# A change to a kernel

A Trainium2 kernel in raw Bass. Each change is traced through the code before it is run; then its result is given, and at the end why.

## The inputs

From the reference program:

~~~python
D_MODEL = 1024
BATCH = 1
SEQ = 512
DEPTH = 1
DEC_BATCH = 8
DEC_SEQ = 4
PAST_LEN = 4096
PAGE_SIZE = 128
N_META = 16
MIX_WIDTH = D_MODEL
GDN_WIDTH = MIX_WIDTH // 2
CONF_WIDTH = MIX_WIDTH - GDN_WIDTH
GDN_HEAD_DIM = 128
GDN_HEADS = GDN_WIDTH // GDN_HEAD_DIM
GDN_CONV = 4
GDN_CHUNK = 64
QKV_WIDTH = 3 * GDN_WIDTH
CONF_CONV = 31
IN_WIDTH = QKV_WIDTH + GDN_WIDTH + 2 * GDN_HEADS + 2 * CONF_WIDTH
N_KEYS = 128
N_EXPERTS = N_KEYS * N_KEYS
PEER_HEADS = 8
PEER_KEY_DIM = 128
PEER_TOPK = 16
PEER_BLOCK = 128
DT_MIN = 0.001
DT_MAX = 0.1
EPS = 1e-6
kernel_name = 'gdn_conformer_peer_hybrid_step'
_drawn_inputs = setup_inputs
def setup_inputs(seed: int = 0) -> dict:
    key = jax.random.key(seed)
    ks = jax.random.split(key, 24)
    f32 = jnp.float32
    def nrm(k, shape, scale):
        return scale * jax.random.normal(k, shape, f32)
    dt = jnp.exp(jax.random.uniform(ks[7], (DEPTH, GDN_HEADS), f32, math.log(DT_MIN), math.log(DT_MAX)))
    return {
        'x_prompt': nrm(ks[0], (BATCH, SEQ, D_MODEL), 1.0),
        'x_sample': nrm(ks[1], (DEC_BATCH, DEC_SEQ, D_MODEL), 1.0),
        'state_gdn': nrm(ks[2], (DEPTH, DEC_BATCH, GDN_HEADS, GDN_HEAD_DIM, GDN_HEAD_DIM), 0.05),
        'state_qkv_conv': nrm(ks[3], (DEPTH, DEC_BATCH, GDN_CONV - 1, QKV_WIDTH), 1.0),
        'state_conf_conv': nrm(ks[4], (DEPTH, DEC_BATCH, CONF_CONV - 1, CONF_WIDTH), 1.0),
        'meta_tokens': nrm(ks[5], (N_META, D_MODEL), 1.0),
        'norm_mix_w': 1.0 + nrm(ks[6], (DEPTH, D_MODEL), 0.02),
        'w_in': nrm(ks[8], (DEPTH, D_MODEL, IN_WIDTH), D_MODEL ** -0.5),
        'conv_qkv_w': nrm(ks[9], (DEPTH, GDN_CONV, QKV_WIDTH), GDN_CONV ** -0.5),
        'a_log': jnp.log(jax.random.uniform(ks[10], (DEPTH, GDN_HEADS), f32, 1.0, 16.0)),
        'dt_bias': dt + jnp.log(-jnp.expm1(-dt)),
        'gdn_norm_w': 1.0 + nrm(ks[11], (DEPTH, GDN_HEAD_DIM), 0.02),
        'conf_dw_w': nrm(ks[12], (DEPTH, CONF_CONV, CONF_WIDTH), CONF_CONV ** -0.5),
        'conf_dw_b': nrm(ks[13], (DEPTH, CONF_WIDTH), 0.02),
        'conf_ln_w': 1.0 + nrm(ks[14], (DEPTH, CONF_WIDTH), 0.02),
        'conf_ln_b': nrm(ks[15], (DEPTH, CONF_WIDTH), 0.02),
        'w_out': nrm(ks[16], (DEPTH, MIX_WIDTH, D_MODEL), MIX_WIDTH ** -0.5),
        'norm_ffn_w': 1.0 + nrm(ks[17], (DEPTH, D_MODEL), 0.02),
        'w_query': nrm(ks[18], (DEPTH, D_MODEL, PEER_HEADS * 2 * PEER_KEY_DIM), D_MODEL ** -0.5),
        'sub_keys': nrm(ks[19], (DEPTH, PEER_HEADS, 2, N_KEYS, PEER_KEY_DIM), PEER_KEY_DIM ** -0.5),
        'expert_u': nrm(ks[20], (DEPTH, N_EXPERTS, D_MODEL), D_MODEL ** -0.5),
        'expert_v': nrm(ks[21], (DEPTH, N_EXPERTS, D_MODEL), PEER_HEADS ** -0.5),
        'final_norm_w': 1.0 + nrm(ks[22], (D_MODEL,), 0.02),
    }
def setup_inputs(seed=0):
    import zlib
    import numpy as np
    out = dict(_drawn_inputs(seed))
    spreads = {}
    factors = {'gdn_norm_w': 36.311,
     'conf_ln_w': 29.482,
     'conf_ln_b': 30.477,
     'final_norm_w': 22.467,
     'norm_ffn_w': 16.386}
    for name, (base, spread) in spreads.items():
        noise = np.random.default_rng([zlib.crc32(name.encode()), seed]).standard_normal(out[name].shape)
        drawn = base * np.exp(spread * noise) if base else spread * noise
        out[name] = jnp.asarray(drawn.astype(out[name].dtype))
    for name, factor in factors.items():
        out[name] = (out[name] * factor).astype(out[name].dtype)
    return out
~~~

## The kernel

This version passes the check below. Parts that the changes do not touch are left out, as marked.

~~~python
from contextlib import ExitStack
import numpy as np
import concourse.bass as bass
from concourse import mybir
F32 = mybir.dt.float32
F32R = mybir.dt.float32r
U32 = mybir.dt.uint32
BF16 = mybir.dt.bfloat16
ALU = mybir.AluOpType
ACT = mybir.ActivationFunctionType
AX = mybir.AxisListType
P = 128
D = 1024
KT = D // P
META, SEQ, NSEQ, STEPS = 16, 512, 8, 4
TP = META + SEQ
TS = NSEQ * STEPS
NT = TP + TS
TB = 112
NTB = NT // TB
HALF = NT // 2
HEADS, DH = 4, 128
QC, CC = 4, 31
QKV, GW, CW = 1536, 512, 512
NQ, NG = QKV // P, CW // P
INW = QKV + GW + 2 * HEADS + 2 * CW
QEXT = (QC - 1) + TP
QSEG = (QC - 1) + STEPS
CEXT = (CC - 1) + TP
CSEG = (CC - 1) + STEPS
# ... lines 31 to 36 left out
CHUNKS = [(0, 128), (128, 128), (256, 128), (384, 128), (512, 16), (TP, TS)]
# ... lines 38 to 82 left out
class Steps:
    def __init__(self, sem, counts):
        self.sem, self.counts, self.n = sem, counts, 0
    def op(self, ins, *name):
        ins.then_inc(self.sem, 1)
        self.n += 1
        if name:
            self.counts[name] = self.n
        return ins
    def now(self, eng):
        if self.n:
            eng.wait_ge(self.sem, self.n)
    def wait(self, eng, *name):
        eng.wait_ge(self.sem, self.counts.get(name, 1))
def linear_blocks():
    z0, ab0 = QKV, QKV + GW
    v0 = ab0 + 2 * HEADS
    blocks = [("ab", 0, [("in", ab0, P)])]
    blocks += [("qkv", i, [("in", WB * i, WB)]) for i in range(QKV // WB)]
    glu = [("glu", c, [("in", v0 + P * c, P), ("in", v0 + CW + P * c, P)]) for c in range(NG)]
    z = [("z", i, [("in", z0 + WB * i, WB)]) for i in range(GW // WB)]
    blocks[1:1] = [glu[0]]
    blocks += [glu[1], z[0], z[1], glu[3], glu[2]]
    blocks += [("out", i, [("out", WB * i, WB)]) for i in range(D // WB)]
    blocks += [("query", i, [("query", WB * i, WB)]) for i in range(2 * PH * KD // WB)]
# ... lines 108 to 114 stand in the diff
def build(nc, ins, outs, counts):
    (x_prompt, x_sample, state_gdn, state_qkv, state_conf, meta, norm_mix_w, w_in, conv_qkv_w, a_log,
     dt_bias, gdn_norm_w, conf_dw_w, conf_dw_b, conf_ln_w, conf_ln_b, w_out, norm_ffn_w, w_query,
     sub_keys, expert_uT, expert_u, expert_v, final_norm_w) = ins
    (y_prompt, y_sample, gdn_prompt, qkv_prompt, conf_prompt, gdn_sample, qkv_sample, conf_sample) = outs
    WEIGHTS = {"in": w_in[0].rearrange("(k p) n -> p k n", p=P),
               "out": w_out[0].rearrange("(k p) n -> p k n", p=P),
               "query": w_query[0].rearrange("(k p) n -> p k n", p=P)}
    h2_dram = nc.dram_tensor("h2_dram", (NTP, P, D), F32, kind="Internal").ap()
    gate_dram = nc.dram_tensor("gate_dram", (P, NK // GE, NGB, GE, GB), F32, kind="Internal").ap()
    act_dram = nc.dram_tensor("act_dram", (NK // 2, P, 2, TD), F32, kind="Internal").ap()
    ctx = ExitStack()
    with ctx:
        def at(name, shape, dt, word):
            return nc.alloc_sbuf_tensor_at(name, shape, dt, offset=base + 4 * word)
        base = -(-nc.sbuf_base // 64) * 64
        room = (nc.sbuf_top - base) // 4
        used = {"all": 0}
        def place(name, shape, dt=F32, region="all"):
            words = int(np.prod(shape[1:])) * mybir.dt.size(dt) // 4
            words = -(-words // 8) * 8
            t = at(name, shape, dt, used[region])
            used[region] += words
            assert used[region] <= room
            return t
# ... lines 140 to 149 left out
        seq_of = place("seq_of", [TS, NSEQ])
        ones = place("ones", [P, P])
        iota = place("iota", [P, P])
        cols = place("cols", [P, 61])
        dwcols = place("dwcols", [P, CC * NG])
        w_wrow = used["all"]
        wrow = place("wrow", [P, D])
        w_xT = used["all"]
        xT = place("xT", [P, 2, KT, NT], F32R)
        WR = place("WR", [P, 2, 2, KT, WB], F32R)
        RAW = place("RAW", [P, 4, KT, WB])
        late = used["all"]
        raws = late - 4 * KT * WB
        used["x"] = used["m"] = used["p"] = used["n"] = late
        h = place("h", [P, NTP, D], region="n")
        xn = place("xn", [P, 2, D], region="n")
        sq = place("sq", [P, D], region="n")
        ss = place("ss", [P, 3 * 8], region="n")
        xnS = at("xnS", [P, D], F32, room - D)
        acc = at("acc", [P, D], F32, room - D)
        qext = place("qext", [P, 2, QEXT + NSEQ * QSEG], region="m")
        w_g = used["m"]
        used["m"] += -(-(CEXT + NSEQ * CSEG) // 8) * 8
        gext = [at(f"gext{i}", [P, CEXT + NSEQ * CSEG], F32, w)
                for i, w in enumerate((w_g, w_wrow, raws + 3 * KT * WB, raws + 3 * KT * WB + D))]
        gate = place("gate", [P, NT], region="m")
        qkvT = place("qkvT", [P, NQ, NT], region="m")
        cT = place("cT", [P, NG, NT], region="m")
        abT = at("abT", [2 * HEADS, NT], F32, used["m"] - NT)
        zT = place("zT", [P, HEADS, NT], region="m")
# ... lines 180 to 186 stand in the diff
        WQ = place("WQ", [P, HEADS, NSEQ, 2 * STEPS], region="m")
        gls = place("gls", [P, NSEQ, HEADS], region="m")
# ... lines 189 to 194 stand in the diff
        sqkv = place("sqkv", [NSEQ * (QC - 1), QKV], region="c")
        scT = place("scT", [P, NG, NSEQ * (CC - 1)], region="c")
        used["d"] = gdn0
        used["d1"] = w_xT
        def delta_set(i, region):
            B = {}
            for name, shape in (("KH", [P, HEADS, DH]), ("KHT", [P, HEADS, P]), ("KE", [P, HEADS, DH]),
                                ("RA", [P, HEADS, 2, DH]), ("RB", [P, HEADS, 2, DH])):
                B[name] = place(f"{name}_{i}", shape, region=region)
            B["M"] = [place(f"M{m}_{i}", [P, HEADS, P], region=region) for m in range(8)]
            B["AT"] = place(f"AT_{i}", [P, HEADS, P], region=region)
            B["VN"] = place(f"VN_{i}", [P, HEADS, DH], region=region)
            return B
        SETS = [delta_set(0, "d"), delta_set(1, "d1")]
        assert used["d1"] <= w_xT + 2 * KT * NT
        m0 = gdn0 + 512 * 7
        OS = at("OS", [P, 2, HEADS, DH], F32, late)
        idx = place("idx", [P, PAIRS], U32, region="p")
        sdot = place("sdot", [P, PAIRS], region="p")
        coef = place("coef", [P, PAIRS], region="p")
        gsum = place("gsum", [P, NTP, PH], region="p")
        fs = place("fs", [P, 24], region="p")
        pick = place("pick", [P, NTP, 3, PAIRS], region="p")
        w_rowg = used["p"]
        rowg = place("rowg", [P, 4, D], region="p")
# ... lines 220 to 232 left out
        eqx = at("eqx", [P, 2 * PH, 2 * NT], BF16, w_xT)
        eqa = eqx[:, :, 0:TOPK * TOPK].rearrange("p c (a r) -> p c a r", r=TOPK)
        sel = at("sel", [P, 2 * PH, TOPK // 2, TOPK], BF16, w_wrow)
# ... lines 236 to 238 left out
        stepb = at("stepb", [P, 2 * PH, TOPK, 2], BF16, w_tri)
        topa = at("topa", [P, PH, 2, TOPK], U32, w_tri + 2 * P)
# ... lines 241 to 243 left out
        SS = [at(f"SS{i}", [P, NSEQ, DH], F32, raws + KT * WB + 1024 * i) for i in range(HEADS)]
        CN = at("CN", [TB, 2, CW], F32, raws + 3 * KT * WB)
        lnst = at("lnst", [TB, NTB, 6 + 2 + 2], F32, late + 1088)
        sqb = [at(f"sqb{i}", [P, NT], F32, m0 + 512 + 1024 * i) for i in range(2)]
        RA2 = at("RA2", [P, 3 * CW], F32, raws)
        KTM = at("KTM", [TS, NSEQ * DH], F32, gdn0 + 512 * 3)
        ONB = [at(f"ONB{i}", [P, HEADS, DH], F32, raws + 3 * KT * WB + D + 512 * i) for i in range(2)]
        RA3 = at("RA3", [CC - 1 + TS, CW], F32, late + 1176 + 832)
        keysrow = at("keysrow", [P, 2 * PH, KD], F32, used["n"])
        wrs = raws - 4 * KT * WB
        RAWP = at("RAWP", [P, 4, 2, D], F32, raws)
        WS = at("WS", [P, 4, 2, D], F32R, wrs)
# ... lines 256 to 259 left out
        yo = at("yo", [P, 2, D], F32, w_rowg)
        sq2 = at("sq2", [P, D], F32, w_rowg + 2 * D)
        assert used["e"] <= room - D
        yoT = at("yoT", [P, 3, D], F32, w_Gt)
        hf = at("hf", [P, NTP, D], F32, w_xT)
        yT = at("yT", [P, KT, TD], F32, w_xT + NTP * D)
        assert NTP * D + KT * TD <= 2 * KT * NT
# ... lines 267 to 276 left out
        V = Steps(sem("vector_done"), counts.setdefault("V", {}))
        A = Steps(sem("scalar_done"), counts.setdefault("A", {}))
        T = Steps(sem("tensor_done"), counts.setdefault("T", {}))
        G = Steps(sem("gpsimd_done"), counts.setdefault("G", {}))
# ... lines 281 to 304 left out
        nb = len(BLOCKS)
        first = {k: next(b for b in range(nb) if BLOCKS[b][0] == k) for k in ("ab", "out", "query")}
        raw_count = []
        for b in range(nb):
            raw_count.append(len(BLOCKS[b][2]) + (raw_count[b - 4] if b >= 4 else 0))
# ... lines 310 to 330 left out
        for n, _ in groups(0) + groups(SAMPLE):
# ... lines 332 to 348 left out
        def side_by_side(tile, ln_tile, filler=iter(())):
# ... lines 350 to 358 left out
            for _ in filler:
# ... lines 360 to 364 left out
        WHERE = {(n, ci): i for i, (n, ci, _) in enumerate(GROUPS)}
# ... lines 366 to 388 left out
        def unit_read(eng, u):
            b = max(b for b in range(nb) if UNIT0[b] <= u)
            (V if BLOCKS[b][0] == "out" else A).wait(eng, "unit", u)
# ... lines 392 to 403 left out
        def mixer_out(k):
            return qkvT[:, k, :] if k < HEADS else cT[:, k - HEADS, :]
        GD, BETA, X2, X3, GC, EG, GL, EL, RQ, RK, BEG, EGL, OSS, EQ = range(14)
        def windows(seqs_, n):
            return bass.AP(seqs_.tensor, seqs_.offset, [seqs_.ap[0], seqs_.ap[1], [1, STEPS], [1, n]])
        block = ctx.enter_context(nc.Block())
        @block.sync
        def _(sp):
# ... lines 412 to 423 left out
                             ).then_inc(s, 16)
                sp.dma_start(dst[0:LASTP, ND, :], x_prompt[0, SEQ - LASTP:SEQ, :]).then_inc(s, 16)
                sp.dma_start(dst[LASTP:DB, ND, :], x_sample.rearrange("b s d -> (b s) d")).then_inc(s, 16)
            def load_row(w, s):
                sp.dma_start(wrow[:], w.to_broadcast([P, D])).then_inc(s, 16)
            load_rows(h, x_in)
            load_row(norm_mix_w, row_in[0])
            def mixer_io():
                sp.dma_start(conf_sample[0][:, 0:CC - 1 - STEPS, :], state_conf[0][:, STEPS:CC - 1, :]
                             ).then_inc(out_done, 16)
                for hh in range(HEADS):
                    V.wait(sp, "low", first["out"] + hh // 2)
                    sp.dma_start(SS[hh][:], state_gdn[0].rearrange("b h k v -> h k b v")[hh]).then_inc(ss_in[hh], 16)
                A.wait(sp, "tails")
                V.wait(sp, "tails")
                sp.dma_start(qkv_prompt[0, 0], RA2[0:QC - 1, 0:QKV]).then_inc(out_done, 16)
                for s in range(1, STEPS):
                    sp.dma_start(qkv_sample[0][:, s - 1, :],
                                 RA2[QC - 1 + s:QC - 1 + s + STEPS * (NSEQ - 1) + 1:STEPS, 0:QKV]
                                 ).then_inc(out_done, 16)
                sp.dma_start(conf_prompt[0, 0], RA3[0:CC - 1, :]).then_inc(out_done, 16)
                sp.dma_start(conf_sample[0][:, CC - 1 - STEPS:, :], RA3[CC - 1:, :]).then_inc(out_done, 16)
                V.wait(sp, "su", SAMPLE - 1)
                sp.dma_start(gdn_prompt[0, 0].rearrange("h k v -> k h v"), state[:]).then_inc(out_done, 16)
                sp.wait_ge(out_done, 16 * 8)
# ... lines 449 to 455 stand in the diff
                    load_rows2(h, h_in)
                    load_row(norm_ffn_w, row_in[1])
                if b == first["out"] + 3:
                    sp.dma_start(keysrow[:], sub_keys[0].rearrange("h p k d -> k (h p) d")).then_inc(keys_in, 16)
                if b in (first["out"] + 4, first["out"] + 5):
                    for hh in (2 * (b - first["out"] - 4), 2 * (b - first["out"] - 4) + 1):
                        V.wait(sp, "ss", hh)
                        sp.dma_start(gdn_sample[0].rearrange("b h k v -> h k b v")[hh], SS[hh][:]
                                     ).then_inc(ss_out, 16)
                    sp.wait_ge(ss_out, 32 * (b - first["out"] - 3))
                if b >= 4:
                    V.wait(sp, "low", b - 4)
                at_ = 0
                for name, c0, n in BLOCKS[b][2]:
                    sp.dma_start(RAW[:, b % 4, :, at_:at_ + n], WEIGHTS[name][:, :, c0:c0 + n]
                                 ).then_inc(raw_in[b % 4], 16)
                    at_ += n
                if b == first["query"] + 5:
                    V.wait(sp, "h2", "last")
                    sp.dma_start(h2_dram[0], h[:, 0, :]).then_inc(h2_done, 16)
                    sp.dma_start(h2_dram[1:NTP, 0:DB, :].rearrange("t p d -> p t d"), h[0:DB, 1:NTP, :]
                                 ).then_inc(h2_done, 16)
            Vw = expert_v[0].rearrange("(p k) d -> p k d", p=NK)
            def load_pair(m):
                slot = (m + 1) % 4
# ... lines 481 to 556 left out
        def _(pool):
# ... lines 558 to 572 left out
            def op(ins, *name):
                G.op(ins, *name)
                G.now(pool)
# ... lines 576 to 586 left out
            keep(pos[:], ALU.is_gt, BIG, 0, [[-1, P]], 1)
            def within(m, width, fill, inner):
                n_ = m.shape[1] // (width if inner else 1)
                v = m.rearrange("p (b w) -> p b w", w=width) if inner else m
                tail = [[0, width]] if inner else []
                keep(v, ALU.is_ge, fill, 0, [[-width, n_]] + tail, 1)
                keep(v, ALU.is_ge, fill, width - 1, [[width, n_]] + tail, -1)
            op(pool.memset(diag16[:], 1.0))
            within(diag16[:], 16, 0.0, True)
            op(pool.memset(same_s[:], 1.0))
            within(same_s[:], STEPS, 0.0, True)
            op(pool.memset(seq_of[:], 1.0))
            within(seq_of[:], STEPS, 0.0, False)
            op(pool.tensor_copy(tri_s[:], tri[0:TS, 0:TS]))
            within(tri_s[:], STEPS, 0.0, True)
            op(pool.tensor_copy(neg_s[:], neg[0:TS, 0:TS]))
            within(neg_s[:], STEPS, -BIG, True)
            op(pool.tensor_copy(pos_s[:], pos[0:TS, 0:TS]))
            within(pos_s[:], STEPS, BIG, True)
            op(pool.iota(iota[:], pattern=[[1, P]], base=0, channel_multiplier=0,
                         allow_small_or_imprecise_dtypes=True), "masks")
            T.wait(pool, "xT", 1, NTB - 1, 1)
            V.wait(pool, "xn", 1, NTB - 1)
            op(pool.memset(qext[:, :, 0:QC - 1], 0.0))
            op(pool.memset(gext[0][:, 0:CC - 1], 0.0))
# ... lines 612 to 617 stand in the diff
                    in_offset=bass.IndirectOffsetOnAxis(ap=idx[:, s_ % PAIRS:s_ % PAIRS + 1], axis=0)
                ).then_inc(rowg_in[s_ % 4], 16)
            for n in range(NK):
                pool.wait_ge(u_high, n + 1)
                if GATE0 <= n <= GATE_END:
                    pool.wait_ge(oh_ready, max(b for b in range(NBAT) if gate_at(b) <= n) + 1)
                pool.tensor_tensor(ws(n)[:, 1], raw(n), ws(n)[:, 0].bitcast(F32), ALU.subtract).then_inc(u_low, 1)
                for s_ in GATHER_AT.get(n, ()):
                    if s_ == 0:
                        V.wait(pool, "idx")
                    if s_ >= 4:
                        pool.wait_ge(dot_done, s_ - 3)
                    gather(expert_u[0], s_)
            for s_ in range(PAIRS):
                if s_ < 4:
                    pool.wait_ge(dot_done, PAIRS - 3 + s_)
                else:
                    pool.wait_ge(axpy_done, s_ - 3)
                gather(expert_v[0], PAIRS + s_)
        @block.tensor
        def _(pe):
            mm = pe.matmul
            G.wait(pe, "ident")
            def constants():
                pe.wait_ge(small_in, 160)
                pe.transpose(bank[4][:, 0:61], crow[:], ident[0:61, 0:61])
                T.op(pe.transpose(bank[4][:, 128:128 + CC * NG], dwrow[:], ident[0:CC * NG, 0:CC * NG]), "cols")
# ... lines 645 to 647 left out
                for c in range(NG):
# ... lines 649 to 663 left out
            def linear(b, between=lambda n: None):
                kind, _, parts = BLOCKS[b]
# ... lines 666 to 725 left out
            for c in range(NG):
                last = pe.transpose(bank[7][0:CC - 1 + TS, P * c:P * c + P], ctail[:, c, :], ident[:])
# ... lines 728 to 739 left out
            def tile(ci):
# ... lines 741 to 825 left out
                if s_:
                    for hh in range(HEADS):
# ... lines 828 to 831 left out
                        for q in range(NSEQ):
# ... lines 833 to 839 left out
                    yield "qs"
                    each("qs", lambda b2, i, hh: pe.transpose(b2[0:c, i * P:(i + 1) * P],
                                                              M[2][:, 1, hh * TS:(hh + 1) * TS], ident[:]), P)
                else:
                    if ci:
                        V.wait(pe, "su", ci - 1)
                    yield "ws"
                    each("ws", lambda b2, i, hh: mm(b2[0:c, i * P:(i + 1) * P], M[2][:, hh, 0:c], state[:, hh, :]),
                         P, (A, "wT"))
                    yield "qs"
                    each("qs", lambda b2, i, hh: mm(b2[0:c, i * P:(i + 1) * P], qkvT[:, hh, c0:c0 + c],
                                                    state[:, hh, :]), P)
                yield "o1"
                each("o1", lambda b2, i, hh: mm(b2[0:c, i * P:(i + 1) * P], AT[0:c, hh, 0:c], VN[0:c, hh, :]),
                     P, (V, "ws"), (V, "kq"))
                if not s_:
                    yield "su"
                    each("su", lambda b2, i, hh: mm(b2[:, i * P:(i + 1) * P], KE[0:c, hh, :], VN[0:c, hh, :]),
                         P, (V, "KE"))
                yield "on"
                each("on", lambda b2, i, hh: pe.transpose(b2[:, i * c:(i + 1) * c], ONB[ci % 2][0:c, hh, :],
                                                          ident[0:c, 0:c]), c, (V, "onb"))
            def ln_tile(ci):
                t = ci - LN
                if ci == ROOTS:
# ... lines 865 to 871 stand in the diff
                                            ident[:])
                    T.op(last, n, ci)
                yield "ln"
                V.wait(pe, "cn", ci)
                free_bank("ln", ci)
                for c in range(NG):
                    last = pe.transpose(gbank("ln", ci)[:, c * TB:(c + 1) * TB], CN[:, t % 2, c * P:(c + 1) * P],
                                        ident[0:TB, 0:TB])
                T.op(last, "ln", ci)
            side_by_side(tile, ln_tile)
            T.counts["mixer", "last"] = T.n
            def sample_state(hh):
                V.wait(pe, f"ktm{hh}", SAMPLE)
                for i in range(2):
                    if hh >= 2:
                        V.wait(pe, f"su{hh - 2}{i}", SAMPLE)
                    b_ = gbank(f"su{hh}{i}", SAMPLE)
                    for q in range(4):
                        last = mm(b_[:, P * q:P * q + P], KTM[0:TS, P * (4 * i + q):P * (4 * i + q) + P],
                                  SETS[0]["VN"][0:TS, hh, :])
                    T.op(last, f"su{hh}{i}", SAMPLE)
            V.wait(pe, "on", SAMPLE - 1)
            A.wait(pe, "ln", LN + NTB - 1)
            sample_state(0)
            V.wait(pe, "mixlow", "last")
# ... lines 897 to 992 left out
        def _(act):
            def fn(out, in_, f, *name, **kw):
                return A.op(act.activation(out, in_, f, **kw), *name)
            def high(b):
                n = sum(x[2] for x in BLOCKS[b][2])
# ... lines 998 to 1001 left out
            def square(k, t):
# ... lines 1003 to 1009 left out
                A.now(act)
# ... lines 1011 to 1021 left out
            def seqs(ap):
                return ap.rearrange("p (q s) -> p q s", q=NSEQ)
            def evacuate(b):
                kind, i, _ = BLOCKS[b]
                for u in range(UNIT0[b], UNIT0[b + 1]):
# ... lines 1027 to 1041 left out
                    elif kind == "qkv":
# ... lines 1043 to 1048 left out
                        else:
                            k = TP - HALF
# ... lines 1051 to 1057 left out
                    elif kind == "glu":
# ... lines 1059 to 1062 left out
                        k = TP - HALF
                        if n == 0:
                            fn(gext[i][:, CC - 1:CC - 1 + HALF], src, ACT.Copy, "unit", u)
                        elif n == 1:
                            x = seqs(gext[i][:, CEXT:])
                            fn(gext[i][:, CC - 1 + HALF:CEXT], bk[:, 0:k], ACT.Copy)
                            fn(x[:, :, CC - 1:], seqs(bk[:, k:HALF]), ACT.Copy, "unit", u)
                            if i == 0:
                                V.wait(act, "scT")
                            fn(x[:, :, 0:CC - 1], seqs(scT[:, i, :]), ACT.Copy, "seqs", i)
                        else:
                            if n == 2 and b > GLUS[0]:
                                V.wait(act, "glu", BLOCKS[max(g for g in GLUS if g < b)][1])
# ... lines 1076 to 1096 left out
            G.wait(act, "zeros")
            def scalars(b):
                if b == SC_AB:
# ... lines 1100 to 1102 left out
                    A.now(act)
# ... lines 1104 to 1114 left out
                if b >= SC_QK - 1 and b < SC_QK - 1 + HEADS:
                    for c in (2 * (b - SC_QK + 1), 2 * (b - SC_QK + 1) + 1):
                        if c >= 2:
                            T.wait(act, "qk2", c - 2)
                        A.now(act)
                        fn(sqb[c % 2][:], qkvT[:, c, :], ACT.Square, "qk2", c)
            done = 0
            for b in range(first["out"]):
                evacuate(b)
                while done < 2 * sum(x[0] == "qkv" for x in BLOCKS[:b]):
# ... lines 1125 to 1129 left out
            A.counts["qtail",] = A.n
# ... lines 1131 to 1137 left out
            def tile(ci):
# ... lines 1139 to 1172 left out
                if s_:
                    yield "wT"
                    T.wait(act, "wT", ci)
                    for hh in range(HEADS):
                        fn(WQ[:, hh, :, 0:STEPS], seqs(gbank("wT", ci)[:, hh * TS:(hh + 1) * TS]), ACT.Copy)
                        fn(WQ[:, hh, :, STEPS:], seqs(qkvT[:, hh, TP:]), ACT.Copy, "wT", ci)
# ... lines 1179 to 1185 left out
            def ln_tile(ci):
# ... lines 1187 to 1196 left out
                for c in range(NG):
                    fn(cT[:, c, t * TB:(t + 1) * TB], gbank("ln", ci)[:, c * TB:(c + 1) * TB], ACT.Silu, "ln", ci,
                       bias=cols[:, 56 + c:57 + c], scale=cols[:, 52 + c:53 + c])
            side_by_side(tile, ln_tile)
            V.wait(act, "delta")
            A.now(act)
            for k in range(KT):
                fn(xT[:, 0, k, :], mixer_out(k), ACT.Copy, "mixhigh", k)
            A.counts["mixer", "last"] = A.n
# ... lines 1206 to 1301 left out
            for t in range(1, NTP):
                T.wait(act, "y", t)
                A.now(act)
# ... lines 1305 to 1309 left out
        def _(dve):
            def op(ins, *name):
                return V.op(ins, *name)
            def chain(ins, *name):
                V.op(ins, *name)
                V.now(dve)
            tt = dve.tensor_tensor
            def low(b):
                n = sum(x[2] for x in BLOCKS[b][2])
# ... lines 1319 to 1321 left out
            def rsqrt_in(src, dst, scale):
                chain(dve.tensor_scalar(dst, src, scale, EPS, ALU.mult, ALU.add))
            def xnorm(k, t):
                A.wait(dve, "ss", k, t)
                op(dve.tensor_scalar(ss[:, 8 + t:9 + t], ss[:, t:t + 1], 1.0 / D, EPS, ALU.mult, ALU.add), "ms", k, t)
# ... lines 1327 to 1342 left out
            def scalars(b):
                if b == SC_AB:
                    G.wait(dve, "masks")
                    T.wait(dve, "ab")
                    for ci, (c0, c) in enumerate(CHUNKS):
                        op(tt(tok[0:c, GD, ci, :], bank[4][0:c, 8 * ci:8 * ci + 4], dtb[0:c, 0:HEADS], ALU.add))
                        op(dve.tensor_copy(tok[0:c, BETA, ci, :], bank[4][0:c, 8 * ci + 4:8 * ci + 8]), "ab")
                elif b == SC_AB + 1:
                    A.wait(dve, "exps")
                    op(dve.tensor_scalar(tok[:, X2], tok[:, X2], 1.0, None, ALU.add))
                    chain(dve.tensor_scalar(tok[:, X3], tok[:, X3], 1.0, None, ALU.add), "exps")
                    op(dve.reciprocal(tok[:, BETA], tok[:, X2]))
                elif b == SC_AB + 2:
                    A.wait(dve, "ln")
                    chain(dve.scalar_tensor_tensor(tok[:, GD], tok[:, GD], 0.0, tok[:, X3], ALU.max, ALU.add))
# ... lines 1358 to 1360 left out
                    op(tt(gm[:], tok[0:TS, GD, SAMPLE, :].unsqueeze(1).to_broadcast([TS, NSEQ, HEADS]),
                          seq_of[:].unsqueeze(2).to_broadcast([TS, NSEQ, HEADS]), ALU.mult), "gm")
                elif b == SC_CUM:
# ... lines 1364 to 1367 left out
                        op(dve.tensor_copy(tok[0:c, GC, ci, :], bank[5][0:c, 8 * ci:8 * ci + 4]))
                        op(dve.tensor_copy(tok[0:n, GL, ci, :], bank[5][0:n, 8 * ci + 4:8 * ci + 8]))
                    V.now(dve)
                    op(tt(tok[:, EL], tok[:, GL], tok[:, GC], ALU.subtract), "cum")
            def conformer_seqs(c):
                if c == 1:
                    T.wait(dve, "ab")
                n = NSEQ * STEPS
                x = gext[c][:, CEXT:].rearrange("p (q s) -> p q s", q=NSEQ)
                w = dwcols[:, c:]
                A.wait(dve, "seqs", c)
                chain(tt(taps[:].rearrange("p (q s) j -> p q s j", q=NSEQ), windows(x, CC),
                         bass.AP(w.tensor, w.offset, [w.ap[0], [0, NSEQ], [0, STEPS], [NG, CC]]), ALU.mult))
                chain(dve.tensor_reduce(cT[:, c, TP:], taps[:], AX.X, ALU.add))
                op(dve.tensor_scalar(cT[:, c, TP:], cT[:, c, TP:], cols[:, 48 + c:49 + c], None, ALU.add))
            def conformer_conv(c):
                d = cT[:, c, 0:TP]
                for j in range(CC):
                    w = dwcols[:, NG * j + c:NG * j + c + 1]
                    x = gext[c][:, j:j + TP]
                    V.now(dve)
                    if j == 0:
                        op(dve.tensor_scalar(d, x, w, cols[:, 48 + c:49 + c], ALU.mult, ALU.add))
                    else:
# ... lines 1392 to 1399 stand in the diff
                    next(convs)
                    pieces[0] += 1
            op(dve.memset(ss[:], 1.0), "ss0", 1)
            for t in range(NTB):
                xnorm(1, t)
                if t:
                    xlow(1, t - 1)
                if t == 2:
                    low(0)
            xlow(1, NTB - 1)
            low(1)
            T.wait(dve, "cols")
            op(dve.tensor_copy(cols[:], bank[4][:, 0:61]))
            op(dve.tensor_copy(dwcols[:], bank[4][:, 128:128 + CC * NG]))
            T.wait(dve, "sqT")
            op(dve.tensor_copy(sqT[:].rearrange("p c n -> p (c n)"), bank[5][:, 0:24 * NQ]), "sqT")
            T.wait(dve, "scT")
            for i in range(2):
                chain(dve.tensor_copy(scT[:, 2 * i:2 * i + 2, :].rearrange("p c n -> p (c n)"),
                                      bank[6 + i][:, 0:480]), "scT")
            for b in range(first["out"]):
                kind, i, _ = BLOCKS[b]
                if kind == "qkv":
                    for c in (2 * i, 2 * i + 1):
                        e = c % 2
                        A.wait(dve, "unit", UNIT0[b] + 2 * (c % 2) + 1)
                        G.wait(dve, "zeros")
                        x, d = qext[:, e, :], qkvT[:, c, 0:TP]
                        xs = qext[:, e, QEXT:].rearrange("p (q s) -> p q s", q=NSEQ)
                        n = NSEQ * STEPS * QC
                        tp = taps[:].rearrange("p n j -> p (n j)")[:, n * e:n * (e + 1)]
                        op(tt(tp.rearrange("p (q s j) -> p q s j", q=NSEQ, s=STEPS), windows(xs, QC),
                              bass.AP(cols[:].tensor, cols[:, c:].offset,
                                      [cols[:].ap[0], [0, NSEQ], [0, STEPS], [NQ, QC]]), ALU.mult))
                        for j in range(QC):
                            w = cols[:, NQ * j + c:NQ * j + c + 1]
                            if j == 0:
                                chain(dve.tensor_scalar(d, x[:, j:j + TP], w, None, ALU.mult))
                            else:
                                chain(dve.scalar_tensor_tensor(d, x[:, j:j + TP], w, d, ALU.mult, ALU.add))
                        chain(dve.tensor_reduce(qkvT[:, c, TP:], tp.rearrange("p (n j) -> p n j", j=QC), AX.X,
                                                ALU.add))
                        V.counts["qconv", c] = V.n
                elif kind == "glu":
                    c = i
                    x = gext[c][:, CC - 1:CEXT]
                    xs = gext[c][:, CEXT:].rearrange("p (q s) -> p q s", q=NSEQ)
                    A.wait(dve, "unit", UNIT0[b] + 3)
                    op(tt(x, x, gate[:, 0:TP], ALU.mult))
                    chain(tt(xs[:, :, CC - 1:], xs[:, :, CC - 1:],
                             gate[:, TP:].rearrange("p (q s) -> p q s", q=NSEQ), ALU.mult), "glu", c)
# ... lines 1451 to 1457 stand in the diff
                    low(b + 2)
                scalars(b)
                conv_to(CONV_BY.get(b, 0))
            T.wait(dve, "qk2", 2 * HEADS - 1)
            for ci, (c0, c) in enumerate(CHUNKS):
                op(dve.tensor_scalar(tok[0:c, RQ, ci, :], bank[7][0:c, 8 * ci:8 * ci + 4], EPS, None, ALU.add))
                op(dve.tensor_scalar(tok[0:c, RK, ci, :], bank[7][0:c, 8 * ci + 4:8 * ci + 8], EPS, None, ALU.add),
                   "qk2")
            A.wait(dve, "rqk")
            op(dve.reciprocal(tok[:, RQ], tok[:, RQ]))
            chain(dve.reciprocal(tok[:, RK], tok[:, RK]))
            chain(dve.tensor_scalar(tok[:, RQ], tok[:, RQ], float(DH) ** -0.5, None, ALU.mult))
            A.wait(dve, "cum")
            op(tt(tok[:, EQ], tok[:, EG], tok[:, RQ], ALU.mult))
            chain(tt(tok[:, BEG], tok[:, EG], tok[:, BETA], ALU.mult))
            T.wait(dve, "tails")
            chain(dve.tensor_copy(RA3[:], bank[7][0:CC - 1 + TS, :]), "tails")
            def tile(ci):
                c0, c = CHUNKS[ci]
                s_ = ci == SAMPLE
                B = SETS[SET[ci]]
                KH, KHT, KE, RA, RB, M, AT, VN = (B[n_] for n_ in ("KH", "KHT", "KE", "RA", "RB", "M", "AT", "VN"))
                def src(n, width=c, heads=HEADS, rows_=c):
                    T.wait(dve, n, ci)
                    return gbank(n, ci)[0:rows_, 0:heads * width].rearrange("p (h n) -> p h n", h=heads)
# ... lines 1483 to 1492 left out
                V.counts["RA", ci] = V.n
                yield "gb"
                chain(tt(sq_(M[7]), src("gb"), rows(GC, c, ci, c), ALU.subtract), "gb", ci)
                op(tt(sq_(M[6]), sq_(M[7]), mask(pos_s if s_ else pos), ALU.add))
                op(tt(sq_(M[5]), sq_(M[7]), mask(neg_s if s_ else neg), ALU.add), "arg", ci)
# ... lines 1498 to 1513 left out
                chain(tt(sq_(M[4]), sq_(M[4]), src("t1"), ALU.add), "t1", ci)
                if not s_:
# ... lines 1516 to 1518 left out
                    chain(tt(sq_(M[4]), sq_(M[4]), src("t2"), ALU.add), "t2", ci)
                    yield "t3"
                    chain(tt(sq_(M[4]), sq_(M[4]), src("t3"), ALU.add), "t3", ci)
# ... lines 1522 to 1531 left out
                if c == P:
                    A.wait(dve, "r0a", ci)
                    for n, x, y, f in (("r1", RB, RA, ALU.add), ("r2", RA, RB, ALU.add), ("r3", RB, RA, ALU.subtract)):
                        for i, ab in enumerate("ab"):
                            yield n + ab
                            if i == 0:
                                V.now(dve)
                            op(tt(two(y, i), two(x, i), src(n + ab, 256, 2), f), n + ab, ci)
                    R = RA
                if s_:
                    yield "sw", HEADS - 1
                    T.wait(dve, "swh", HEADS - 1)
                    sv = gbank("sw", ci)[:, 0:256].rearrange("p (g x) -> p g x", x=2 * STEPS)
                    for i in range(2):
                        op(dve.tensor_copy(M[2][:, i, :].rearrange("p (g x) -> p g x", x=STEPS),
                                           sv[:, :, STEPS * i:STEPS * (i + 1)]), "sw", ci)
                yield "ws"
                V.now(dve)
# ... lines 1550 to 1557 left out
                chain(tt(O, O, M[3][0:c], ALU.add))
                chain(tt(M[3][0:c], O, O, ALU.mult))
                chain(dve.tensor_reduce(tok[0:c, OSS, ci, :], M[3][0:c], AX.X, ALU.add))
                op(dve.tensor_scalar(tok[0:c, OSS, ci, :], tok[0:c, OSS, ci, :], 1.0 / DH, EPS, ALU.mult, ALU.add),
                   "oss", ci)
                if not s_:
                    yield "su"
                    chain(tt(state[:], state[:], rows(EGL, P, ci, P), ALU.mult))
                    chain(tt(state[:], state[:], src("su", P, HEADS, P), ALU.add), "su", ci)
# ... lines 1567 to 1574 left out
                op(dve.scalar_tensor_tensor(qkvT[:, 0:HEADS, c0:c0 + c], src("on", c, HEADS, P), cols[:, 60:61],
                                            zT[:, :, c0:c0 + c], ALU.mult, ALU.mult), "on", ci)
            def ln_tile(ci):
# ... lines 1578 to 1588 left out
                op(dve.tensor_scalar(lnst[:, t, 8:9], lnst[:, t, 7:8], EPS, None, ALU.add), "cvar", ci)
# ... lines 1590 to 1595 left out
            side_by_side(tile, ln_tile, convs)
            def sample_state(hh):
                if hh:
                    T.wait(dve, f"su{hh - 1}1", SAMPLE)
                op(tt(KTM[:].rearrange("p (b d) -> p b d", b=NSEQ),
                      SETS[0]["KE"][0:TS, hh, :].unsqueeze(1).to_broadcast([TS, NSEQ, DH]),
                      seq_of[:].unsqueeze(2).to_broadcast([TS, NSEQ, DH]), ALU.mult), f"ktm{hh}", SAMPLE)
                dve.wait_ge(ss_in[hh], 16)
                S_ = SS[hh]
                op(tt(S_[:], S_[:], gls[:, :, hh:hh + 1].to_broadcast([P, NSEQ, DH]), ALU.mult))
                yield
                V.now(dve)
                for i in range(2):
                    T.wait(dve, f"su{hh}{i}", SAMPLE)
                    op(tt(S_[:, 4 * i:4 * i + 4], S_[:, 4 * i:4 * i + 4],
                          gbank(f"su{hh}{i}", SAMPLE)[:, :].rearrange("p (q n) -> p q n", q=4), ALU.add),
                       f"su{hh}{i}", SAMPLE)
                V.counts["ss", hh] = V.n
# ... lines 1614 to 1619 left out
            V.counts["mixlow", "last"] = V.n
            for _ in state_:
# ... lines 1622 to 1624 left out
            V.counts["mixer", "last"] = V.n
            for b in range(first["out"], first["query"]):
                i = BLOCKS[b][1]
# ... lines 1628 to 1630 left out
                for t in range(NTP):
# ... lines 1632 to 1634 left out
                    op(tt(x, x, bank[(UNIT0[b] + t) % 4][0:n, 0:WB], ALU.add), "unit", UNIT0[b] + t)
                    V.counts["h2", t] = V.n
# ... lines 1637 to 1641 left out
                for _ in state_:
# ... lines 1643 to 1648 left out
            V.counts["h2", "last"] = V.n
# ... lines 1650 to 1653 left out
            def top(best_, besti_, v, n):
                for c in range(n):
                    op(dve.max(best_(c)[:, 0:8], v(c)))
                V.now(dve)
# ... lines 1658 to 1660 left out
                V.now(dve)
# ... lines 1662 to 1664 left out
                V.now(dve)
# ... lines 1666 to 1668 left out
                V.now(dve)
# ... lines 1670 to 1672 left out
                V.now(dve)
            for b in range(first["query"], nb):
                if b + 2 < nb:
                    low(b + 2)
                for ct in (2 * (b - first["query"]), 2 * (b - first["query"]) + 1):
                    A.wait(dve, "score", ct)
                    for _ in top(lambda t: best[0:PT[t][1], t, ct, :], lambda t: besti[0:PT[t][1], t, ct, :],
                                 lambda t: sring[0:PT[t][1], ct % 4, t, :], NTP):
                        pass
                    V.counts["top1", ct] = V.n
            def level_two(t):
# ... lines 1684 to 1687 left out
                def sums(a0, a1, w):
                    shape = [n, PH, a1 - a0, w]
                    return tt(cv[:, :, at_:at_ + (a1 - a0) * w].rearrange("p h (a b) -> p h a b", b=w),
                              av[:, :, a0:a1].unsqueeze(3).to_broadcast(shape),
                              bv[:, :, 1, 0:w].unsqueeze(2).to_broadcast(shape), ALU.add)
# ... lines 1693 to 1725 left out
                chain(tt(lv, a2[:, :, :, 0, :], a2[:, :, :, 1, :], ALU.add))
                for x in range(2):
                    op(dve.tensor_reduce(pick[0:n, t, x].rearrange("p (h r) -> p h r", h=PH),
                                         lv.rearrange("p (h x) a r -> p h x r a", x=2)[:, :, x], AX.X, ALU.add))
                V.now(dve)
                yield
            def weigh(t):
# ... lines 1733 to 1736 left out
                chain(dve.tensor_reduce(gs, gv, AX.X, ALU.add))
# ... lines 1738 to 1771 left out
            def dot(s_):
# ... lines 1773 to 1775 left out
                dve.tensor_tensor_reduce(junk[:], rowg[:, s_ % 4, :], xnP, 1.0, 0.0, ALU.mult, ALU.add,
# ... lines 1777 to 1781 left out
            def axpy(s_):
# ... lines 1783 to 1785 left out
                dve.scalar_tensor_tensor(acc[:], rowg[:, s_ % 4, :], coef[:, s_:s_ + 1], acc[:], ALU.mult, ALU.add
# ... lines 1787 to 1792 left out
            op(dve.tensor_scalar(firsts[:, 0, WIDE:, :],
                                 iota[:, WIDE:TOPK].unsqueeze(2).to_broadcast([P, TOPK - WIDE, TOPK]),
                                 float(NARROW), float(WIDE * (TOPK - NARROW)), ALU.mult, ALU.add))
            chain(dve.tensor_copy(firsts[:, 1], iota[:, 0:TOPK].unsqueeze(2).to_broadcast([P, TOPK, TOPK])))
            for _ in level_two(0):
                pass
            op(dve.scalar_tensor_tensor(idx[:], pick[:, 0, 0, :], float(NK), pick[:, 0, 1, :], ALU.mult, ALU.add),
               "idx")
            A.wait(dve, "xnP")
            for i, _ in enumerate(level_two(1)):
                if i in (4, 6, 8):
                    next_dot()
            for i, _ in enumerate(level_two(2)):
# ... lines 1806 to 1812 left out
            later = (None for t in range(3, NTP) for _ in level_two(t))
# ... lines 1814 to 1822 left out
            for _ in range(PAIRS - dots_by(NBAT - 1)):
                next_dot()
            op(dve.memset(acc[:], 0.0))
            for e in range(NK):
# ... lines 1827 to 1842 left out
                if e == AX_END + 2:
                    dve.wait_ge(axpy_done, PAIRS)
                    dve.wait_ge(hf_in, 32)
                    op(tt(hf[:, 0, :], hf[:, 0, :], acc[:], ALU.add), "hf", 0)
                if e == AX_END + 6:
                    A.wait(dve, "ss", 3, 0)
                    op(dve.tensor_scalar(fs[:, 8:9], fs[:, 0:1], 1.0 / D, EPS, ALU.mult, ALU.add), "ms", 3, 0)
# ... lines 1850 to 1863 left out
            for t in range(1, NTP):
# ... lines 1865 to 1867 left out
                op(dve.tensor_scalar(fs[0:DB, 8 + t:9 + t], fs[0:DB, t:t + 1], 1.0 / D, EPS, ALU.mult, ALU.add),
# ... lines 1869 to 1874 left out
OUTPUTS = [(1, SEQ, D), (NSEQ, STEPS, D), (1, 1, HEADS, DH, DH), (1, 1, QC - 1, QKV), (1, 1, CC - 1, CW),
           (1, NSEQ, HEADS, DH, DH), (1, NSEQ, QC - 1, QKV), (1, NSEQ, CC - 1, CW)]
def kernel(**inputs):
    from concourse import bacc
    from concourse.bass_utils import run_bass_kernel_spmd
    counts = {}
    for _ in range(2):
# ... lines 1882 to 1892 left out
        build(nc, ins, outs, counts)
    r = run_bass_kernel_spmd(nc, [arrays], core_ids=[0])
    return tuple(r.results[0][f"out_{i}"] for i in range(len(OUTPUTS)))
~~~

## The check

Each version is built for the chip and then run in the instruction-level simulator with its race detector on. The run must end, and the outputs must be finite and agree with the reference within bounds. A version can fail by a data race, a semaphore race, a deadlock, NaN or inf, wrong values, a read of memory that it has not written, or a refusal by the build. The simulator fills memory that was never written with NaN and refuses most reads of bytes that still belong to an earlier tile.

## Change 1, to the kernel above

~~~diff
--- before.py
+++ after.py
@@ -108,7 +108,7 @@
     return blocks
 BLOCKS = linear_blocks()
 GLUS = [b for b, x in enumerate(BLOCKS) if x[0] == "glu"]
-CONV_BY = {2: 5, 3: 10, 4: 16, 5: 21, 6: 26, 7: CC, 9: CC + 12, 10: CC + 26, 11: 2 * CC + 4, 12: 2 * CC + 10}
+CONV_BY = {9: 10, 10: 20, 11: CC, 12: CC + 6}
 UNIT0 = [0]
 for _kind, _, _parts in BLOCKS:
     UNIT0.append(UNIT0[-1] + (NTP if _kind == "out" else 2 * sum(n for _, _, n in _parts) // P))
@@ -180,7 +180,7 @@
         sqT = place("sqT", [P, NQ, NSEQ * (QC - 1)], region="m")
         qtail = place("qtail", [P, NQ, (QC - 1) + TS], region="m")
         ctail = place("ctail", [P, NG, (CC - 1) + TS], region="m")
-        taps = place("taps", [P, NSEQ * STEPS, CC], region="m")
+        ctmp = place("ctmp", [P, NT], region="m")
         tok = place("tok", [P, 14, len(CHUNKS), HEADS], region="m")
         state = place("state", [P, HEADS, DH], region="m")
         dtb = place("dtb", [P, 2 * HEADS], region="m")
@@ -189,6 +189,7 @@
         gm = place("gm", [TS, NSEQ, HEADS], region="m")
         gdn0 = used["m"]
         used["c"] = gdn0
+        taps = at("taps", [P, NSEQ * STEPS, CC], F32, gdn0 + 5696)
         crow = place("crow", [61, P], region="c")
         dwrow = place("dwrow", [CC * NG, P], region="c")
         sconf = place("sconf", [120, 2, CW], region="c")
@@ -449,7 +450,7 @@
             for b in range(nb):
                 if b == first["out"] + 2:
                     mixer_io()
-                    V.wait(sp, "cconv", 2)
+                    G.wait(sp, "cconv", 2)
                     V.wait(sp, "mixlow", "last")
                     T.wait(sp, "mixer", "last")
                     A.wait(sp, "mixer", "last")
@@ -612,6 +613,25 @@
             op(pool.memset(gext[1][:, 0:CC - 1], 0.0))
             op(pool.memset(tok[:], 1.0))
             op(pool.memset(state[:], 0.0), "zeros")
+            for c in (0, 2):
+                V.wait(pool, "glu", c)
+                if c == 2:
+                    op(pool.memset(gext[2][:, 0:CC - 1], 0.0))
+                    G.now(pool)
+                d = cT[:, c, 0:TP]
+                for j in range(CC):
+                    w = dwcols[:, NG * j + c:NG * j + c + 1]
+                    x = gext[c][:, j:j + TP]
+                    if j == 0:
+                        op(pool.tensor_scalar(d, x, w, cols[:, 48 + c:49 + c], ALU.mult, ALU.add))
+                    else:
+                        op(pool.tensor_scalar(ctmp[:, 0:TP], x, w, None,
+                                              ALU.mult))
+                    G.now(pool)
+                    if j:
+                        op(pool.tensor_tensor(d, d, ctmp[:, 0:TP], ALU.add))
+                        G.now(pool)
+                G.counts["cconv", c] = G.n
             def gather(table, s_):
                 pool.indirect_dma_start(
                     out=rowg[:, s_ % 4, :], out_offset=None, in_=table,
@@ -865,7 +885,8 @@
                     return
                 for n in ("cs", "cn"):
                     yield n
-                    V.wait(pe, "cconv", 2)
+                    V.wait(pe, "cconv", 3)
+                    G.wait(pe, "cconv", 2)
                     free_bank(n, ci)
                     for c in range(NG):
                         last = pe.transpose(gbank(n, ci)[0:TB, c * P:(c + 1) * P], cT[:, c, t * TB:(t + 1) * TB],
@@ -1392,8 +1413,7 @@
                         op(dve.scalar_tensor_tensor(d, x, w, d, ALU.mult, ALU.add))
                     V.counts["cconv", c] = V.n
                     yield
-            glus = [BLOCKS[b][1] for b in GLUS]
-            convs = (None for c in glus for _ in conformer_conv(c))
+            convs = (None for c in (1, 3) for _ in conformer_conv(c))
             pieces = [0]
             def conv_to(n):
                 while pieces[0] < n:
@@ -1451,7 +1471,7 @@
                     op(dve.tensor_copy(ctail[:, c, 0:CC - 1], x[:, TP - (CC - 1):]))
                     op(dve.tensor_copy(ctail[:, c, CC - 1:].rearrange("p (q s) -> p q s", q=NSEQ),
                                        xs[:, :, CC - 1:]), "ctail")
-                    if c >= 2:
+                    if c == NG - 1:
                         op(dve.memset(gext[c][:, 0:CC - 1], 0.0))
                     conformer_seqs(c)
                 if b + 2 < nb:
~~~

### Trace

1. Hunks in order.
   - `CONV_BY` becomes `{9: 10, 10: 20, 11: CC, 12: CC + 6}`.
   - `taps` leaves region m, and `ctmp` [P, NT] takes its place there. `taps` is now fixed at `gdn0 + 5696`.
   - sync waits `G ("cconv", 2)` instead of V before the `h` reload.
   - pool gains convolutions 0 and 2. They touch gext[0], gext[2], cT, ctmp, cols and dwcols.
   - PE waits both V `cconv 3` and G `cconv 2` before transposing cT.
   - DVE `convs` covers only channels 1 and 3, and its memset covers only gext[3].

2. Block order follows from `linear_blocks`: ab is 0, glu0 is 1, and qkv is 2 to 7 (`for c in (2 * i, 2 * i + 1)` gives WB = 256). Then come glu1 at 8, z at 9 and 10, glu3 at 11, glu2 at 12 and out from 13. Could a DVE piece run before its input? Pieces 0 to 9 run at b=9, after glu1 at 8. Pieces up to 30 are done at b=11. Pieces 31 to 36 run at b=12, and channel 3 was gated at b=11. The inputs exist. 25 pieces remain for the mixer filler.

3. Does `taps` collide where it now lies? Its size is 32 * 31 = 992 words, so it covers gdn0+5696 to 6688.
   - Region c sums to 128 + 128 + 1024 + 1536 + 960 = 3776, so it ends below.
   - `m0` is gdn0+3584. sqb[0] covers 4096 to 4656 and sqb[1] covers 5120 to 5680. Both end before 5696.
   - Set 0 has M starting at 3584, so M[4] is 5632 to 6144, M[5] runs to 6656 and M[6] starts there. `taps` overlaps these three.
   - The last use of `taps` is in DVE's block loop, at `conformer_seqs(2)`, b=12. The printed DVE writes to M[4], M[5] and M[6] come in `tile`, later on the same queue, behind `chain` waits. The chain on `tensor_reduce` waits for the read to finish. ACT's early M writes are in lines left out.

4. Space: region m shrinks by 992 - 560 = 432 words. Set 0 ends at gdn0 + 8704, so `taps` is inside a span that was already reserved. No sum is needed.

5. Is ctmp fresh and private? The initial region n holds h, xn, sq and ss: at most 5120 + 2048 + 1024 + 24 = 8216 words from late. ctmp lies after qext 1176, gext0 832, gate 560, qkvT 6720, cT 2240, zT 2240, sqT, qtail and ctail, so above 13768. Only pool writes and reads it. For j=1 pool writes ctmp[0:528], waits `G.now(pool)`, reads it in the add, then waits again. The write at j=2 follows that wait. The Trainium skill's GPSIMD page warns that consecutive Pool instructions are no barrier between cores. Here each one is followed by a semaphore wait, and the same partitions are used.

6. Who supplies the inputs of convolution 0? `V.wait(pool, "glu", 0)` carries a V count reached after the DVE copies into cols and dwcols and after both gating products, since those products end in a chain. ACT's raw writes to gext[0] precede them through `A.wait(dve, "unit", UNIT0[b] + 3)`. The 30 leading zeros were pool's own memset, and the local `op` already does `G.now(pool)`. The last trip, j=30, reads columns 30 to 557, and CEXT is 558. In bounds.

7. Convolution 2: gext[2] lies at raws + 6144, in RAW slot 3. Does the pool memset of columns 0 to 29 race with RAW readers or with a load? Slot 3 last held b=11, and glu3 and glu2 evacuation follow its use. `V glu 2` comes after low(11) on DVE and after A's unit for block 12. The next load into slot 3 is b=15, which is first out + 2, and sync waits `G cconv 2` first. The old DVE memset was removed for c=2, and pool's replaces it before j=0, with a wait. DVE meanwhile only reads the other columns of gext[2] for ctail and the sequences.

8. cT writes: pool writes cT[:, c, 0:528] and DVE `conformer_seqs(c)` writes columns 528 to 559, so they are disjoint. abT aliases the last NT words of cT, which is channel 3, so pool's channels 0 and 2 miss it. Both channels start above word 9288, past the early h area.

9. gext[0] now stays live later than b=7. Who else writes late+1176 to 2008? OS covers late to late+1024, lnst covers 1088 to 1138, and RA3 starts at 2008. None touches it. The h reload at out+2 does, and `G cconv 2` comes after convolution 0 on pool.

10. The sync wait on V cconv formerly covered channel 3 too. Is gext[3], in slot 3, now exposed to the b=15 load? `V.wait(sp, "mixlow", "last")` remains, and the convs filler is given to `side_by_side` before that count. Covered.

11. CN lies at raws+6144, exactly over gext[2]. DVE could write CN while pool still reads. CN holds normalised values made from the PE transposes `cs` and `cn`. PE performs those only after `G.wait(pe, "cconv", 2)`, so the chain goes pool, PE, DVE. The details of DVE `ln_tile` are partly left out, but it consumes these banks. ACT's later cT writes follow T `ln`, on the same chain.

12. ONB lies at raws+7168, over gext[3], which the DVE filler still reads. The order used to be 0, 1, 3, 2 with 72 pieces done, leaving 21 of channel 3. Now 25 remain. Both the reads and the "onb" value are on DVE. The pace of the filler is in left-out lines 350 to 364. Tile 0 passes gb, t1 to t3, six r stages, ws and o1 before onb, with another set interleaved. Four more pieces are a small shift, but this one does not close fully.

13. Deadlock: pool waits only on V glu 0 and V glu 2, which DVE reaches without any new G event; "zeros" is counted before the convolutions. PE waits for V cconv 3, which now needs 25 filler pieces, where the old cconv 2 needed 52. So DVE reaches it no later in its filler. Gathers merely come after the convolutions in pool's queue. No cycle.

14. Operands: SBUF fp32 `tensor_scalar` with [P,1] scalars of one dtype, and an SBUF `tensor_tensor`, with no PSUM on pool. Multiply then add rounds much as the fused form did. PE's V cconv 3 count also covers `conformer_seqs(2)`, since the last pieces follow b=12.

15. Weighing: the riskiest new access is pool's long read of gext[2] under CN and the slot 3 load. It is closed by `G.wait(pe, "cconv", 2)` and `G.wait(sp, "cconv", 2)`. The residue is the ONB pacing. A pass is expected.

Verdict before the run: it passes the check (chance of passing: 84 in 100).

### Result

The version passed the check. It also gave the right result on a Trainium2 chip.

## Why change 1 passed

A near version failed with a data race:

~~~text
RaceCondition: Single-core race (core 0)
WRITE(sqb0_163) without proper synchronization with prior op READ(taps_86) which is DVE instruction #158, but this WRITE is only synchronized with DVE instructions through #151.
Prior Instruction I-18061 : DVE TensorReduce wait:S[vector_done]>=157 out=[dt.float32@cT_80_set+1088:[[2240, 128], [1, 32]]] in=[dt.float32@taps_86_set:[[992, 128], [31, 32], [1, 31]]] op=AluOpType.add axis=AxisListType.X  update:S[vector_done]++1
[cut]
~~~

From that version to this one:

~~~diff
--- before.py
+++ after.py
@@ -181,5 +181,4 @@
         qtail = place("qtail", [P, NQ, (QC - 1) + TS], region="m")
         ctail = place("ctail", [P, NG, (CC - 1) + TS], region="m")
-        taps = at("taps", [P, NSEQ * STEPS, CC], F32, late + 20000)
         ctmp = place("ctmp", [P, NT], region="m")
         tok = place("tok", [P, 14, len(CHUNKS), HEADS], region="m")
@@ -191,4 +190,5 @@
         gdn0 = used["m"]
         used["c"] = gdn0
+        taps = at("taps", [P, NSEQ * STEPS, CC], F32, gdn0 + 5696)
         crow = place("crow", [61, P], region="c")
         dwrow = place("dwrow", [CC * NG, P], region="c")
~~~

The easiest place to break is the new home of `taps`. ACT fills `sqb` with squares while DVE is still in its block loop, and no printed line in that ACT path waits for a DVE read of `taps`. Only disjoint addresses keep the two apart. From the printed shapes, `gdn0` is late+16464. `sqb[0]` covers gdn0+4096 to 4656 and `sqb[1]` covers gdn0+5120 to 5680. `taps` at `gdn0 + 5696` starts 16 words later.

The near version used `late + 20000`, so `taps` covered late+20000 to 20992, while `sqb[0]` starts at late+20560. The message names that pair: a write of sqb0 against the DVE TensorReduce that reads `taps`, instruction #158, with ordering only through #151. Its output offset, 1088 = 560 + 528, identifies it as `conformer_seqs(1)`. The deciding rule comes from the message: an overlapping write must be ordered after the read.

The Pool convolutions hold for another reason. Each dependent step is followed by `G.now(pool)`, as the GPSIMD page asks where cores could differ. `G.wait(pe, "cconv", 2)` and `G.wait(sp, "cconv", 2)` keep `CN` and the reload behind Pool's reads.

The trace in hindsight. Step 3 decided it: it set `taps` against both `sqb` buffers, the very pair of the near failure, and its numbers recount correctly. Steps 7 and 11 close Pool's long read of `gext[2]`.

Step 8 is false in "Both channels start above word 9288": channel 0 starts exactly at late+9288 and channel 2 at late+10408. The finding is unaffected.

Step 5's 5120 words for `h` rest on NTP, which is not printed. Steps 3, 11 and 12 rest partly on left-out lines: ACT's early M writes, the middle of `ln_tile`, and the filler pacing over `ONB`. The result settles these doubts for the runs made; it does not show which left-out line closes each.

To carry over. When a scratch buffer moves to a fixed offset, turn it and every fixed-offset neighbour into words from one base, and check its live time against writers on other engines that never wait for its readers.
